# A change to a kernel

A Trainium2 kernel in Tile for eight cores. Each change is traced through the code before it is run; then its result is given, and at the end why.

## The inputs

From the reference program:

~~~python
D_MODEL = 1024
BATCH = 1
SEQ = 256
DEPTH = 2
CHUNK = 64
MIX_WIDTH = D_MODEL
N_MIXERS = 4
GROUP_WIDTH = MIX_WIDTH // N_MIXERS
POOL_WINDOWS = (2, 4, 8, 16)
POOL_GROUP = GROUP_WIDTH // len(POOL_WINDOWS)
SGU_HEADS = 4
SGU_BLOCK = 128
SGU_HEAD_DIM = GROUP_WIDTH // SGU_HEADS
LRU_BLOCKS = 4
LRU_BLOCK_DIM = GROUP_WIDTH // LRU_BLOCKS
CONV_WIDTH = 4
LRU_C = 8.0
HGRN_HEADS = 4
HGRN_HEAD_DIM = GROUP_WIDTH // HGRN_HEADS
N_IN_SLICES = 9
IN_WIDTH = N_IN_SLICES * GROUP_WIDTH
D_FF = 7 * D_MODEL // 2
N_EXPERTS = 8
TOP_K = 2
N_DENSE = (DEPTH + 1) // 2
N_MOE = DEPTH // 2
EPS = 1e-6
MIN_FORGET = 1e-30
kernel_name = 'hybrid_stream_block'
~~~

The reference program's inputs, by name, type and shape, before any split over the cores:

~~~text
x: bfloat16 [1, 256, 1024]
c: bfloat16 [1, 1024]
w_mod: bfloat16 [2, 1024, 6144]
b_mod: bfloat16 [2, 6144]
norm_mix: bfloat16 [2, 1024]
norm_ffn: bfloat16 [2, 1024]
norm_final: bfloat16 [1024]
w_in: bfloat16 [2, 1024, 2304]
w_out: bfloat16 [2, 1024, 1024]
pool_w: bfloat16 [2, 4, 64, 64]
pool_scale: bfloat16 [2, 256]
pool_out_norm: bfloat16 [2, 256]
sgu_ws: bfloat16 [2, 4, 128, 128]
sgu_b: bfloat16 [2, 4, 128]
sgu_out_norm: bfloat16 [2, 256]
conv_w: bfloat16 [2, 4, 256]
conv_b: bfloat16 [2, 256]
lru_wa: bfloat16 [2, 4, 64, 64]
lru_ba: bfloat16 [2, 256]
lru_wx: bfloat16 [2, 4, 64, 64]
lru_bx: bfloat16 [2, 256]
lru_lambda: bfloat16 [2, 256]
lru_out_norm: bfloat16 [2, 256]
hgrn_gamma: bfloat16 [2, 256]
hgrn_out_norm: bfloat16 [2, 256]
ffn_w1: bfloat16 [1, 1024, 3584]
ffn_w3: bfloat16 [1, 1024, 3584]
ffn_w2: bfloat16 [1, 3584, 1024]
router_w: bfloat16 [1, 1024, 8]
router_b: bfloat16 [1, 8]
moe_w1: bfloat16 [1, 8, 1024, 3584]
moe_w3: bfloat16 [1, 8, 1024, 3584]
moe_w2: bfloat16 [1, 8, 3584, 1024]
~~~

## The kernel

This version passes the check below. Parts that the changes do not touch are left out, as marked.

~~~python
import numpy as np
import ml_dtypes
import concourse.bass as bass
import concourse.tile as tile
from concourse import mybir
from concourse.dve_ops import TENSOR_MUL_SAT
BF = mybir.dt.bfloat16
F32 = mybir.dt.float32
AF = mybir.ActivationFunctionType
OP = mybir.AluOpType
G8 = [list(range(8))]
H4 = ("core_a", "core_b")
A8 = ("core_a", "core_b", "hbm")
EPS = 1e-6
def input_shard_spec():
    return {
        "w_mod": (None, None, A8),
        "b_mod": (None, A8),
        "w_out": (None, None, A8),
        "pool_w": (None, H4, None, None),
        "pool_scale": (None, H4),
        "sgu_ws": (None, H4, None, None),
# ... lines 23 to 38 left out
def _tables():
# ... lines 40 to 52 left out
    for L in (1, 2, 4, 8):
        lv.append((s // (2 * L) == t // (2 * L)) & (s % (2 * L) < L) & (t % (2 * L) >= L))
    for i, m in enumerate(lv):
        m6[:, i, :] = np.tile(m.astype(np.float32), (4, 1))
# ... lines 57 to 69 left out
    iot = np.tile(np.arange(1, 257, dtype=np.float32)[None, :], (128, 1))
# ... lines 71 to 74 left out
def kernel(tc, ins, outs):
    nc = tc.nc
    V, S, PE, GP, SP = nc.vector, nc.scalar, nc.tensor, nc.gpsimd, nc.sync
    ET = mybir.EngineType
    out = outs[0]
    cnp, pnp = _tables()
    ctab = nc.inline_tensor(cnp, name="ctab")
    ptab = nc.inline_tensor(pnp, name="ptab")
    NB = 14
    I32 = mybir.dt.int32
    with tc.sbuf_pool(name="cst", bufs=1) as cst, tc.sbuf_pool(name="wk", bufs=1) as wk, \
            tc.sbuf_pool(name="wt", bufs=1) as wp, tc.psum_pool(name="ps", bufs=8) as pp, \
            tc.manual_schedule(engines={ET.Activation, ET.PE, ET.DVE, ET.Pool}):
        def ps():
            return pp.tile([128, 512], F32, name="ps", tag="ps")
        def psb():
            return pp.tile([128, 1024], BF, name="psb", tag="ps")
        def t_(name, shape, dt=F32, pool=wk, **kw):
            return pool.tile(shape, dt, name=name, tag=kw.pop("tag", name), **kw)
        def c_(name, shape, dt=BF):
            return cst.tile(shape, dt, name=name, tag=name)
        gate = [None]
        def ld(out_, in_):
            d = SP.dma_start(out=out_, in_=in_)
            if gate[0] is not None:
                tc.add_manual_dep(d.ins, gate[0].ins.name,
                                  mybir.DependencyInfo(mybir.DependencyClass.Sync, mybir.DependencyReason.DATA),
                                  reason="pace the weight loads")
            return d
        def wtile(name, shape):
            return wp.tile(shape, BF, name=name, tag="mw", bufs=NB)
        def load_mod(l, mid=None):
            v = ins["w_mod"][l].rearrange("(k p) n -> p k n", p=128)
            w = [wtile(f"wm{l}{q}", [128, 8, 384]) for q in range(2)]
            for q in range(2):
                ld(w[q][:], v[:, :, q * 384:(q + 1) * 384])
                if mid is not None and q == 0:
                    mid()
            return w
# ... lines 114 to 117 left out
        GP.dma_start(out=c8[:], in_=ins["c"][0].rearrange("(k p) -> k p", p=128))
        con = c_("con", [128, cnp.shape[1]])
        S.dma_start(out=con[:, 0:128], in_=ctab[:, 0:128])
        vrow, prow = c_("vrow", [52, 128]), c_("prow", [34, 128])
        GP.memset(prow[:], 0.0)
        def vrows():
            SP.dma_start(out=vrow[0:12, :], in_=ins["b_mod"][:, :].rearrange("l (m p) -> (l m) p", p=128))
            SP.dma_start(out=vrow[12:28, :], in_=ins["norm_mix"][:, :].rearrange("l (k p) -> (l k) p", p=128))
            SP.dma_start(out=vrow[28:44, :], in_=ins["norm_ffn"][:, :].rearrange("l (k p) -> (l k) p", p=128))
            SP.dma_start(out=vrow[44:52, :], in_=ins["norm_final"][:].rearrange("(k p) -> k p", p=128))
        wm0 = load_mod(0, lambda: vrows())
# ... lines 129 to 141 left out
        FS = (5, 6, 3, 8, 4, 1)
        def load_wf(l, wf=None, parts=range(6)):
            wf = wf or wtile(f"wf{l}", [128, 8, 384])
            v = ins["w_in"][l].rearrange("(k p) n -> p k n", p=128)
            for i in parts:
                ld(wf[:, :, i * 64:(i + 1) * 64], v[:, :, bass.ds(FS[i] * 256 + sp_h * 64, 64)])
            return wf
        def load_wtk(l):
            wtk = wtile(f"wtk{l}", [128, 8, 384])
            v = ins["w_in"][l].rearrange("(k p) n -> p k n", p=128)
            ld(wtk[:, :, 0:256], v[:, :, 512:768])
            ld(wtk[:, :, 256:320], v[:, :, bass.ds(sp_h * 64, 64)])
            ld(wtk[:, :, 320:384], v[:, :, bass.ds(7 * 256 + sp_h * 64, 64)])
            return wtk
        def load_wout(l):
            w = t_("wo", [128, 8, 128], BF)
            v = ins["w_out"][l].rearrange("(m h q) n -> m q h n", m=4, q=64)
            for m in range(4):
                ld(w[(m % 2) * 64:(m % 2) * 64 + 64, m // 2::2, :], v[m])
            return w
        wf0 = load_wf(0, None, range(0, 3))
        SP.dma_start(out=prow[16:24, 0:64], in_=ins["conv_w"][:, :, :].rearrange("l k c -> (l k) c"))
        SP.dma_start(out=prow[26:28, 0:64], in_=ins["lru_ba"][:, :])
        SP.dma_start(out=prow[26:28, 64:128], in_=ins["lru_bx"][:, :])
        SP.dma_start(out=prow[28:30, 0:64], in_=ins["lru_lambda"][:, :])
        SP.dma_start(out=prow[30:32, 0:64], in_=ins["pool_scale"][:, :])
        for hf in range(2):
            SP.dma_start(out=prow[24:26, hf * 64:hf * 64 + 64], in_=ins["conv_b"][:, :])
            SP.dma_start(out=prow[32:34, hf * 64:hf * 64 + 64], in_=ins["hgrn_gamma"][:, :])
        for m, nme in enumerate(("pool_out_norm", "sgu_out_norm", "lru_out_norm", "hgrn_out_norm")):
            GP.dma_start(out=prow[(m // 2) * 8:(m // 2) * 8 + 8, (m % 2) * 64:(m % 2) * 64 + 64], in_=ins[nme][:, :].rearrange("l (h q) -> (l h) q", q=64))
        wtk0 = wtile("wtk0", [128, 8, 384])
        win = [(wf0, wtk0), None]
        def small(eng, tl, src):
            eng.dma_start(out=tl, in_=src)
        wax, ws = c_("wax", [64, 2, 128]), c_("ws", [128, 2, 128])
        small(GP, wax[:, :, 0:64], ins["lru_wa"][:, 0].rearrange("l i j -> i l j"))
        small(GP, wax[:, :, 64:128], ins["lru_wx"][:, 0].rearrange("l i j -> i l j"))
        small(GP, ws[:], ins["sgu_ws"][:, 0].rearrange("l t s -> t l s"))
        pw, sgb = c_("pw", [64, 2, 64]), c_("sgb", [1, 2, 128])
        gain, pm = c_("gain", [128, 2, 8]), c_("pm", [128, 2, 256])
        rw, rb = c_("rw", [128, 8, 8]), c_("rb", [1, 8])
        wo = [None, None]
        def later_loads():
            v = ins["w_in"][0].rearrange("(k p) n -> p k n", p=128)
            load_wf(0, wf0, range(3, 6))
            ld(con[:, 128:], ctab[:, 128:])
            ld(wtk0[:, :, 0:256], v[:, :, 512:768])
            ld(wtk0[:, :, 256:320], v[:, :, bass.ds(sp_h * 64, 64)])
            ld(wtk0[:, :, 320:384], v[:, :, bass.ds(7 * 256 + sp_h * 64, 64)])
            ld(pm[:], ptab[bass.ds(sp_h, 1)].rearrange("o p b t -> p (o b) t"))
            ld(pw[:], ins["pool_w"][:, 0].rearrange("l i j -> i l j"))
            ld(sgb[:], ins["sgu_b"][:, 0:1].rearrange("l o t -> o l t"))
        ones, ones64, RS1, xpad = c_("ones", [128, 128]), c_("ones64", [128, 64]), c_("RS1", [128, 256]), c_("xpad", [64, 259])
        zt = c_("zt", [128, 128])
        V.memset(ones[:], 1.0)
        V.memset(ones64[:], 1.0 / 64)
# ... lines 199 to 206 left out
        V.tensor_copy(id32[:], ident)
        def warm(n):
            p_ = ps()
            for _ in range(n):
                PE.matmul(p_[:], wz[:, 0:128], wz[:], start=True, stop=True)
        def rsq(dst, src, tmp):
            S.activation(tmp, src, AF.Ln, bias=EPS)
            S.activation(dst, tmp, AF.Exp, scale=-0.5)
        def sil2(dst, th, x):
            V.scalar_tensor_tensor(dst, th, 1.0, x, OP.add, OP.mult)
# ... lines 217 to 225 left out
        ssx = c_("ssx", [128, 2], F32)
        for b in range(2):
            junk = wk.tile([128, 1024], BF, name="junk", tag="sq")
# ... lines 229 to 231 left out
        cth = c_("cth", [128, 8], F32)
        S.activation(cth[:], cps[:, 0:8], AF.Tanh, scale=0.5)
        cact = c_("cact", [128, 8])
        sil2(cact[:], cth[:], cps[:, 0:8])
        S.preload_act_table_set("natural_log_exp_and_others")
        def collective(dst, src, **kw):
            with tc.collective(replica_groups=G8, shared_outs=[dst], sems=1) as cc:
                (r,) = cc.sems
                n = cc.remote_dma_broadcast_einops(dst, src, remote_sem=r, **kw)
                cc.wait_inc(r, n, acquire=[dst])
        def reduce_own(part, tag, meanwhile=None):
            got = t_("got" + tag, [128, 8, 256], BF, tag=tag)
            collective(got[:], part[:], rearrange="R p S t -> S p R t")
            if meanwhile is not None:
                meanwhile()
            p_ = ps()
            for r in range(8):
                PE.matmul(p_[:, 0:256], ident, got[:, r, :], start=(r == 0), stop=(r == 7))
            return p_
        mo_gate = []
        def do_mod(l, w):
            mp = ps()
            for m in range(6):
                for k in range(8):
                    PE.matmul(mp[:, m:m + 1], w[m // 3][:, k, (m % 3) * 128:(m % 3) * 128 + 128], cact[:, k:k + 1], start=(k == 0), stop=(k == 7))
            mo = c_(f"mo{l}", [128, 6], F32)
            mg = V.scalar_tensor_tensor(mo[:], mp[:, 0:6], 0.5, bmod[:, l, :], OP.mult, OP.add)
            mc = c_(f"mc{l}", [128, 8, 6], F32)
            mo_gate.append(mg)
            collective(mc[:], mo[:], repeat="R p m -> S p R m")
            return mc
        def mod_cols(l, mc):
            mcf = mc[:].rearrange("p r m -> p (r m)")
            gc = c_(f"gc{l}", [128, 2, 8], F32)
            V.scalar_tensor_tensor(gc[:, 0, :], mcf[:, 8:16], 1.0, nmix[:, l, :], OP.add, OP.mult)
            shb = c_(f"shb{l}", [128, 2, 8])
            V.tensor_copy(shb[:, 0, :], mcf[:, 0:8])
            i_ = V.tensor_copy(shb[:, 1, :], mcf[:, 24:32])
            V.scalar_tensor_tensor(gc[:, 1, :], mcf[:, 32:40], 1.0, nffn[:, l, :], OP.add, OP.mult)
            go = c_(f"go{l}", [128, 2], F32)
            V.tensor_copy(go[:, 0:1], mcf[:, bass.ds(v_pid + 16, 1)])
            V.tensor_copy(go[:, 1:2], mcf[:, bass.ds(v_pid + 40, 1)])
            return mcf, gc, shb, go, i_
        xown = c_("xown", [128, 256], F32)
        V.tensor_copy(xown[:], xall[:, bass.ds(v_pid, 1), 0:256].rearrange("p o t -> p (o t)"))
# ... lines 277 to 286 left out
        lbt, hc = c_("lbt", [128, 1], F32), c_("hc", [128, 4], F32)
        def derive_params():
            p_ = psb()
            PE.transpose(p_[:, 0:34], prow[:], ident[0:34, 0:34])
            V.tensor_copy(pcf[:], p_[:, 0:34])
            V.tensor_copy(gain[:].rearrange("p l (h a) -> p a l h", a=2), p_[:, 0:16].rearrange("p (a l h) -> p a l h", a=2, l=2))
            V.tensor_scalar(baxh[:], pcf[:, 26:28], 0.5, None, OP.mult)
        def derive_taps(l):
            for k in range(4):
                GP.tensor_scalar(cdg[:, l, k, :].rearrange("p (a c) -> p a c", a=2), ident[0:64, 0:64].unsqueeze(1).to_broadcast([64, 2, 64]), cvwf[:, l, k:k + 1], None, OP.mult)
        def derive_ws():
            for l in range(2):
                p_ = psb()
                PE.transpose(p_[:, 0:128], ws[:, l, :], ident)
                V.tensor_mul(wsT[:, l, :], p_[:, 0:128], tri)
        def derive_tanh():
            V.tensor_sub(lbt[:], gam[:, 1:2], gam[:, 0:1])
            S.activation(lbt[:], lbt[:], AF.Tanh, scale=0.5)
            V.tensor_scalar(hc[:, 0:1], lbt[:], -0.25, 0.25, OP.mult, OP.add)
            V.tensor_scalar(hc[:, 1:2], lbt[:], 0.25, 0.75, OP.mult, OP.add)
            V.tensor_scalar(hc[:, 2:3], lbt[:], 0.125, -0.125, OP.mult, OP.add)
            V.tensor_scalar(hc[:, 3:4], lbt[:], -0.125, 0.125, OP.mult, OP.add)
        def derive_log():
            V.scalar_tensor_tensor(la[:], lam, -1.0, lam, OP.mult, OP.min)
            S.activation(la[:], la[:], AF.Exp)
            S.activation(la[:], la[:], AF.Ln, bias=1.0)
            V.tensor_scalar(lamf[:], lam, 0.0, None, OP.min)
            V.tensor_sub(c2[:], lamf[:], la[:])
            V.tensor_scalar(c2[:], c2[:], 4.0, None, OP.mult)
            V.tensor_scalar(c16[:], c2[:], 2.0, None, OP.mult)
        def norm(ss):
            ln = wk.tile([128, 2], F32, name="nln", tag="nln", bufs=2)
            rs = wk.tile([128, 2], F32, name="nrs", tag="nrs", bufs=2)
            si = wk.tile([128, 2], BF, name="nsi", tag="nsi", bufs=2)
            S.activation(ln[:], ss, AF.Ln, scale=1.0 / 1024, bias=EPS)
            S.activation(rs[:], ln[:], AF.Exp, scale=-0.5)
            S.activation(si[:], ln[:], AF.Exp, scale=0.5)
            return rs, si
        def token_ss(xa):
            ss = wk.tile([128, 2], F32, name="nss", tag="nss", bufs=2)
            i_ = V.tensor_reduce(ss[:], xa[:, :, 256:260].bitcast(F32).rearrange("p r b -> p b r"), mybir.AxisListType.X, OP.add)
            return ss[:]
        def split_r(rs):
            rh = wk.tile([128, 2, 2], BF, name="nrh", tag="nrh", bufs=2)
            V.tensor_copy(rh[:, 0, :], rs[:])
            V.tensor_sub(rh[:, 1, :], rs[:], rh[:, 0, :])
            return rh
        def spread_r(rh):
            p_ = ps()
            for b in range(2):
                for i in range(2):
                    PE.matmul(p_[:, b * 128:(b + 1) * 128], rh[:, i, b:b + 1].to_broadcast([128, 128]), ident, start=(i == 0), stop=(i == 1))
            R_ = t_("R_", [128, 256])
            V.tensor_copy(R_[:], p_[:, 0:256])
            return R_
        def spread_s(si):
            p_ = ps()
            for b in range(2):
                PE.matmul(p_[0:1, b * 128:(b + 1) * 128], si[:, b:b + 1], ident, start=True, stop=True)
            srow = t_("srow", [1, 256], BF)
            S.copy(srow[:], p_[0:1, 0:256])
            return srow
        p_ = psb()
        PE.transpose(p_[:, 0:52], vrow[:], ident[0:52, 0:52])
        V.tensor_copy(vcf[:], p_[:, 0:52])
        mod = [None, None]
        mc0 = do_mod(0, wm0)
        gate[0] = mo_gate[0]
        PM = {}
        for L in (1, 2, 4, 8, 16, 32, 64):
            PM[L] = c_(f"PM{L}", [128, 2, 128], F32)
            GP.memset(PM[L][:], 1.0)
        later_loads()
        rs0, _si = norm(ssx[:])
        R0 = spread_r(split_r(rs0))
        R0b = t_("R0b", [128, 256], BF)
        S.copy(R0b[:], R0[:])
        xr0 = t_("xr0", [128, 8, 256], BF, tag="ys")
        for k in range(8):
            V.tensor_mul(xr0[:, k, :], xall[:, k, 0:256], R0b[:])
        derive_params()
        warm(10)
        derive_log()
        derive_taps(0)
        derive_taps(1)
        mod[0] = mod_cols(0, mc0)
        def gained(xa, g):
            xg = t_("xg", [128, 8, 256], BF)
            for k in range(8):
                V.tensor_scalar(xg[:, k, :], xa[:, k, 0:256], g[:, k:k + 1], None, OP.mult)
            return xg
        def bias_rows(sh, ws_):
            rows = []
            for i, w in enumerate(ws_):
                n = w.shape[2]
                p_ = ps()
                for k in range(8):
                    PE.matmul(p_[0:1, 0:n], sh[:, k:k + 1], w[:, k, :], start=(k == 0), stop=(k == 7))
                r_ = wk.tile([1, n], BF, name="brow", tag=f"brow{i}", bufs=1)
                S.copy(r_[:], p_[0:1, 0:n])
                rows.append(r_)
            return rows
        def share(psrc, g, at_x=None):
            xs_ = t_("xs", [128, 130])
            xs = xs_[:].bitcast(BF)
            V.scalar_tensor_tensor(xs[:, 0:256], psrc, g, xown[:], OP.mult, OP.add)
            sqx = t_("sqx", [128, 256], BF)
            V.tensor_mul(sqx[:], xs[:, 0:256], xs[:, 0:256])
# ... lines 395 to 404 left out
            warm(8)
            return xa
        moe = []
        def load_moe(cnt_):
            for _ in range(cnt_):
                i = len(moe)
                if i < 14:
                    w = wtile(f"mw{i}", [128, 2, 8, 256])
                    e, q = i // 7, i % 7
                    for n, nme in enumerate(("moe_w1", "moe_w3")):
                        ld(w[:, n], ins[nme][0, e].rearrange("(k p) n -> p k n", p=128)[:, :, q * 256:(q + 1) * 256])
                else:
                    w = wtile(f"mw{i}", [128, 14, 256])
                    q, e = (i - 14) // 2, (i - 14) % 2
                    for n in range(2):
                        ld(w[:, n * 7:n * 7 + 7, :], ins["moe_w2"][0, e].rearrange("(f p) n -> p f n", p=128)[:, n * 7:n * 7 + 7, q * 256:(q + 1) * 256])
                moe.append(w)
        def mixers(l, xa, ss, at_y=None, at_x=None, fill=lambda: None, filled=None):
            wf, wtk = win[l]
            mcf, gc, shb, go, _ = mod[l]
            if l == 0:
                xg = t_("xg", [128, 8, 256], BF)
                for k in range(8):
                    V.tensor_scalar(xg[:, k, :], xr0[:, k, :], gc[:, 0, k:k + 1], mcf[:, k:k + 1], OP.mult, OP.add)
            else:
                rs, si = norm(ss)
                xg = t_("xg", [128, 8, 256], BF)
                rh = None
                for k in range(8):
                    if k == 4:
                        rh = split_r(rs)
                    V.tensor_scalar(xg[:, k, :], xa[:, k, 0:256], gc[:, 0, k:k + 1], None, OP.mult)
            def feat(c0):
                p_ = ps()
                for k in range(8):
                    PE.matmul(p_[:, 0:256], wf[:, k, c0:c0 + 128], xg[:, k, :], start=(k == 0), stop=(l == 0 and k == 7))
                return p_
            def feat_bias(p_, c0):
                if l:
                    PE.matmul(p_[:, 0:256], brow[0][0:1, c0:c0 + 128], srow[0:1, :], start=False, stop=True)
            def toks(p_, b, ks):
                for k in ks:
                    PE.matmul(p_[:, 0:384], xg[:, k, b * 128:(b + 1) * 128], wtk[:, k, :], start=(k == 0), stop=(l == 0 and k == 7))
                if l and ks[-1] == 7:
                    PE.matmul(p_[:, 0:384], srow[0:1, b * 128:(b + 1) * 128], brow[1][0:1, :], start=False, stop=True)
            psC = feat(0)
            if l:
                srow = spread_s(si)
                R = spread_r(rh)
            feat_bias(psC, 0)
            psB = feat(128)
            feat_bias(psB, 128)
            S.preload_act_table_set("exp_and_others")
            thH = t_("thH", [128, 2, 128])
            Qr = t_("Qr", [128, 128])
            if l:
                vH = t_("vH", [128, 2, 128])
                for w in (1, 0):
                    for b in range(2):
                        V.tensor_mul(vH[b * 64:b * 64 + 64, w, :], psC[w * 64:w * 64 + 64, b * 128:(b + 1) * 128], R[w * 64:w * 64 + 64, b * 128:(b + 1) * 128])
                S.activation(thH[:], vH[:], AF.Tanh, scale=0.5)
                V.tensor_mul(xpad[:, 3:259], psB[0:64, 0:256], R[0:64, :])
                sil2(Qr[:], thH[:, 0, :], vH[:, 0, :])
            else:
                for w in (1, 0):
                    for b in range(2):
                        S.activation(thH[b * 64:b * 64 + 64, w, :], psC[w * 64:w * 64 + 64, b * 128:(b + 1) * 128], AF.Tanh, scale=0.5)
                V.tensor_copy(xpad[:, 3:259], psB[0:64, 0:256])
                for b in range(2):
                    sil2(Qr[b * 64:b * 64 + 64, :], thH[b * 64:b * 64 + 64, 0, :], psC[0:64, b * 128:(b + 1) * 128])
            Fp = t_("Fp", [128, 256])
            if l == 0:
                V.tensor_scalar(Fp[:, 0:128], thH[:, 1, :], 0.5, 0.5, OP.mult, OP.add)
            else:
                V.tensor_scalar(Fp[:, 0:128], thH[:, 1, :], hc[:, 0:1], hc[:, 1:2], OP.mult, OP.add)
            V.tensor_scalar(Fp[:, 0:128], Fp[:, 0:128], 1e-30, None, OP.max)
            P = {1: Fp[:, 0:128]}
            off, L = 128, 1
            def pm_fill(L):
                n = 64 // L
                pv = P[L].rearrange("p (n s) -> p n s", s=2)
                kv = PM[L][:, 0, :].rearrange("p (n s l) -> p n s l", s=2, l=L)
                qv = PM[L][:, 1, :].rearrange("p (n s l) -> p n s l", s=2, l=L)
                GP.tensor_copy(kv[:, :, 0, :], pv[:, :, 1:2].to_broadcast([128, n, L]))
                GP.tensor_copy(qv[:, :, 1, :], pv[:, :, 0:1].to_broadcast([128, n, L]))
            pm_fill(1)
            KQ = wk.tile([128, 2, 128], F32, name="KQ", tag="KQ", bufs=5)
            between = [lambda: V.tensor_mul(KQ[:, 1, :], Qr[:], P[1]),
                       lambda: V.tensor_scalar(KQ[:, 0, :], P[1], -0.5, 0.5, OP.mult, OP.add)]
            while L < 64:
                n = 64 // L
                P[2 * L] = Fp[:, off:off + n]
                pv = P[L].rearrange("p (n s) -> p n s", s=2)
                V.tensor_mul(P[2 * L], pv[:, :, 0], pv[:, :, 1])
                if between:
                    between.pop(0)()
                off += n
                L *= 2
                pm_fill(L)
            wos = t_("wos", [128, 8, 128], BF)
            GP.tensor_mul(wos[:], wo[l][:], gain[:, l, :].unsqueeze(2).to_broadcast([128, 8, 128]))
            if l:
                vg = t_("vg", [128, 256])
                V.tensor_mul(vg[64:128, :], psB[64:128, 0:256], R[64:128, :])
            psA = feat(256)
            feat_bias(psA, 256)
            psT = [ps(), ps()]
            toks(psT[0], 0, range(0, 2))
# ... lines 513 to 517 left out
            xcb = t_("xcb", [64, 256], BF)
            S.activation(xcb[:], psX[0:64, 0:256], AF.Identity, bias=cvbf[0:64, l:l + 1])
            S.activation(xc2[64:128, :], psX[64:128, 0:256], AF.Identity, bias=cvbf[64:128, l:l + 1])
            thg = t_("thg", [128, 256])
            S.activation(thg[64:128, :], vg[64:128, :] if l else psB[64:128, 0:256], AF.Tanh, scale=0.5)
            psG = ps()
            PE.matmul(psG[:, 0:256], wax[:, l, :], xcb[:], start=True, stop=True)
            thG = t_("thG", [128, 256])
            S.activation(thG[:], psG[:, 0:256], AF.Tanh, scale=0.5, bias=baxh[:, l:l + 1])
            aa = t_("aa", [64, 256])
            S.activation(aa[:], thG[0:64, :], AF.Exp, scale=c2[:, l:l + 1], bias=c2[:, l:l + 1])
            st = t_("st", [64, 256])
            S.activation(st[:], thG[0:64, :], AF.Exp, scale=c16[:, l:l + 1], bias=c16[:, l:l + 1])
            S.preload_act_table_set("gelu_apprx_tanh_and_others")
            psS, psF = [ps(), ps()], (psX[:, 256:384], psG[:, 256:384])
            def diag(idx, Kt, Qt):
                for b in range(2):
                    for qd in range(4):
                        c0 = qd * 32
                        PE.matmul(psS[b][c0:c0 + 32, idx * 32:idx * 32 + 32], Kt[b * 64:b * 64 + 64, c0:c0 + 32],
                                  Qt[b * 64:b * 64 + 64, c0:c0 + 32], start=True, stop=True)
            def off_blocks(L, KQ):
                for b in range(2):
                    for c0 in range(0, 128, 2 * L):
                        PE.matmul(psF[b][c0:c0 + L, c0 + L:c0 + 2 * L], KQ[b * 64:b * 64 + 64, 0, c0:c0 + L],
                                  KQ[b * 64:b * 64 + 64, 1, c0 + L:c0 + 2 * L], start=True, stop=True)
            def up(L):
                nk = wk.tile([128, 2, 128], F32, name="KQ", tag="KQ", bufs=5)
                V.tensor_mul(nk[:], KQ[:], PM[L][:])
                return nk
            for b in range(2):
                PE.matmul(psF[b], zt[b * 64:b * 64 + 64, :], zt[b * 64:b * 64 + 64, :], start=True, stop=True)
            diag(0, KQ[:, 0, :], Qr)
            diag(1, KQ[:, 0, :], KQ[:, 1, :])
            KQ = up(1)
            toks(psT[1], 1, range(0, 3))
            diag(2, KQ[:, 0, :], KQ[:, 1, :])
            KQ = up(2)
            toks(psT[1], 1, range(3, 6))
            uu = t_("uu", [128, 256])
            if l:
                vA = t_("vA", [128, 256])
                V.tensor_mul(vA[:], psA[:, 0:256], R[:])
            vf = t_("vf", [128, 2, 256])
            tok = t_("tok", [128, 2, 128], BF)
            S.activation(vf[:, 0, :], psT[0][:, 0:256], AF.Gelu_apprx_tanh, scale=rs[:, 0:1] if l else 1.0)
            S.activation(tok[:, 0, :], psT[0][:, 256:384], AF.Copy, scale=rs[:, 0:1] if l else 1.0)
            S.activation(uu[:], vA[:] if l else psA[:, 0:256], AF.Gelu_apprx_tanh)
            diag(3, KQ[:, 0, :], KQ[:, 1, :])
            KQ = up(4)
            toks(psT[1], 1, range(6, 8))
            S.activation(vf[:, 1, :], psT[1][:, 0:256], AF.Gelu_apprx_tanh, scale=rs[:, 1:2] if l else 1.0)
            S.activation(tok[:, 1, :], psT[1][:, 256:384], AF.Copy, scale=rs[:, 1:2] if l else 1.0)
            diag(4, KQ[:, 0, :], KQ[:, 1, :])
            og = t_("og", [128, 256])
            sil2(og[64:128, :], thg[64:128, :], vg[64:128, :] if l else psB[64:128, 0:256])
            KQ = up(8)
            off_blocks(16, KQ)
            KQ = up(16)
            off_blocks(32, KQ)
            sm = t_("sm", [128, 2, 5, 32])
            for b in range(2):
                V.tensor_mul(sm[:, b], psS[b][:, 0:160].rearrange("p (l t) -> p l t", l=5), m5)
            KQ = up(32)
            sr = t_("sr", [128, 2, 32])
            V.tensor_reduce(sr[:], sm[:].rearrange("p b l t -> p b t l"), mybir.AxisListType.X, OP.add)
            Sd = t_("Sd", [128, 2, 4, 32], BF)
            V.tensor_mul(Sd[:], qm.unsqueeze(1).to_broadcast([128, 2, 4, 32]), sr[:].unsqueeze(2).to_broadcast([128, 2, 4, 32]))
            gx = t_("gx", [64, 256])
            sil2(gx[:], thG[64:128, :], xc2[64:128, :])
            V.tensor_scalar(st[:], st[:], 1.0, 1.0, OP.min, OP.subtract)
            off_blocks(64, KQ)
            Sf = t_("Sf", [128, 2, 128], BF)
            for b in range(2):
                S.copy(Sf[:, b, :], psF[b])
            S.preload_act_table_set("natural_log_exp_and_others")
            Kx, Qx = t_("Kx", [64, 128]), t_("Qx", [64, 128])
            V.tensor_mul(Qx[:], KQ[64:128, 1, :], PM[64][64:128, 1, :])
            V.tensor_mul(Kx[:], KQ[0:64, 0, :], PM[64][0:64, 0, :])
            for _ in range(3):
                fill()
            ps3 = ps()
            PE.matmul(ps3[:, 0:128], Kx[:], Qx[:], start=True, stop=True)
            s3 = t_("s3", [128, 128], BF)
            V.tensor_copy(s3[:], ps3[:, 0:128])
            y2 = t_("y2", [128, 2, 256], BF)
            psD = ps()
            for b in range(2):
                PE.matmul(psD[0:64, 0:256], tok[:, b, 0:64], pm[:, b, :], start=(b == 0), stop=(b == 1))
            psO = ps()
            for b in range(2):
                oo = psO[64:128, b * 128:(b + 1) * 128]
                vt = tok[:, b, 64:128]
                PE.matmul(oo, vt, Sd[:, b].rearrange("p q t -> p (q t)"), start=True, stop=False)
                PE.matmul(oo, vt, Sf[:, b, :], start=False, stop=(b == 0))
                if b == 1:
                    PE.matmul(oo, tok[:, 0, 64:128], s3[:], start=False, stop=True)
            if l == 0:
                derive_ws()
            mv = t_("mv", [128, 2, 2])
            for b in range(2):
                bs = wk.tile([128, 6], F32, name="bs", tag="bs", bufs=2)
                V.bn_stats(bs[:], vf[:, b, :])
                V.bn_aggr(mv[:, b, :], bs[:])
            dT = t_("dT", [64, 256], BF)
            V.tensor_copy(dT[:], psD[0:64, 0:256])
            sqo = t_("sqo", [128, 256], BF)
            S.activation(sqo[64:128, :], psO[64:128, 0:256], AF.Square)
            S.activation(st[:], st[:], AF.Ln, scale=-0.25, bias=1e-37)
            S.activation(st[:], st[:], AF.Exp, scale=0.5)
            rsq(mv[:, :, 1], mv[:, :, 1], mv[:, :, 1])
            psN = ps()
            PE.matmul(psN[64:128, 0:256], ones64[64:128, :], sqo[64:128, :], start=True, stop=True)
            rso = t_("rso", [128, 256])
            rsq(rso[64:128, :], psN[64:128, 0:256], rso[64:128, :])
            psP = ps()
            PE.matmul(psP[0:64, 0:256], pw[:, l, :], dT[:], start=True, stop=True)
            S.activation(y2[0:64, 0, :], psP[0:64, 0:256], AF.Copy, scale=pscf[:, l:l + 1])
            V.scalar_tensor_tensor(og[64:128, :], psO[64:128, 0:256], 0.5, og[64:128, :], OP.mult, OP.mult)
            V.tensor_mul(gx[:], gx[:], st[:])
            hh = t_("hh", [64, 256])
            V.tensor_tensor_scan(hh[:], aa[:], gx[:], 0.0, OP.mult, OP.add)
            GP.tensor_mul(y2[0:64, 1, :], uu[0:64, :], hh[:])
            for _ in range(3):
                fill()
            vn = t_("vn", [128, 2, 64], BF)
            psZ = ps()
            for b in range(2):
                V.tensor_scalar(vn[:, b, :], vf[:, b, bass.ds(v_h * 64, 64)], mv[:, b, 0:1], mv[:, b, 1:2], OP.subtract, OP.mult)
                zz = psZ[64:128, b * 128:(b + 1) * 128]
                PE.matmul(zz, ones[0:1, 0:64], sgb[:, l, :], start=True, stop=False)
# ... lines 649 to 653 left out
            if l == 0:
                ld(f2[:], ins["ffn_w2"][0].rearrange("(f p) n -> p f n", p=112))
                load_moe(1)
            else:
                load_moe(2)
            yg = t_("yg", [128, 8, 256], BF)
            collective(yg[:], ysd[:], repeat="R p t -> S p R t")
            if filled is not None:
                filled()
            after = at_y() if at_y is not None else None
            warm(6 if l == 0 else 9)
            sq = t_("sq", [128, 8, 256], BF)
            V.tensor_mul(sq[:, 0:8:2, :], yg[:, 0:8:2, :], yg[:, 0:8:2, :])
            S.activation(sq[0:64, 1:8:2, :], yg[0:64, 1:8:2, :], AF.Square)
            if after is not None:
                after()
            RS0 = t_("RS0", [128, 256], BF)
            for j in range(2):
                p_ = ps()
                if j == 0:
# ... lines 674 to 676 left out
                    rsq(RS0[:], p_[:, 0:256], rl[:])
                else:
                    for hh_ in range(4):
                        PE.matmul(p_[0:64, 0:256], blk[0:64, 0:64], sq[0:64, 2 * hh_ + 1, :], start=(hh_ == 0), stop=(hh_ == 3))
# ... lines 681 to 689 left out
            return share(psY[:, 0:256], go[:, 0:1], at_x)
        def reduce_share(part, go, at_rs, at_x):
            p_ = reduce_own(part, "sq", at_rs)
            return share(p_[:, 0:256], go[:, 1:2], at_x)
# ... lines 694 to 696 left out
        for w in (f1t, f3t):
            GP.memset(w[:, 3584:3600], 0.0)
        f1, f3 = (w[:, 0:3584].rearrange("p (k n) -> p k n", k=8) for w in (f1t, f3t))
        f2 = wtile("f2", [112, 4, 1024])
        ld(f1[:], ins["ffn_w1"][0].rearrange("(k p) n -> p k n", p=128))
        ld(f3[:], ins["ffn_w3"][0].rearrange("(k p) n -> p k n", p=128))
        brow = [None, None]
        fb = []
        late = {}
        def fb_fill():
            if not fb:
                fb.extend([ps(), 0])
            p_, n = fb
            i, f = n // 4, n % 4
            for k in range(8):
                PE.matmul(p_[:, n:n + 1], (f1t, f3t)[i][:, k * 448 + f * 112:k * 448 + f * 112 + 128], mod[0][2][:, 1, k:k + 1], start=(k == 0), stop=(k == 7))
            fb[1] += 1
        fbc = c_("fbc", [112, 8], F32)
        def at_y0():
            fb_fill()
            while fb[1] < 8:
                fb_fill()
            return lambda: V.tensor_copy(fbc[:], fb[0][0:112, 0:8])
        def mod_fill():
            if "mp" not in late:
                late["mp"], late["m"] = ps(), 0
            m = late["m"]
            if m == 6:
                return
            for k in range(8):
                PE.matmul(late["mp"][:, m:m + 1], wm1[m // 3][:, k, (m % 3) * 128:(m % 3) * 128 + 128], cact[:, k:k + 1], start=(k == 0), stop=(k == 7))
            late["m"] = m + 1
        def mod_send():
            mo = c_("mo1", [128, 6], F32)
            V.scalar_tensor_tensor(mo[:], late["mp"][:, 0:6], 0.5, bmod[:, 1, :], OP.mult, OP.add)
            late["mc"] = c_("mc1", [128, 8, 6], F32)
            collective(late["mc"][:], mo[:], repeat="R p m -> S p R m")
        xa = mixers(0, xall, ssx[:], at_y=at_y0, fill=mod_fill, filled=mod_send)
        mcf, gc, shb, go, _ = mod[0]
        ss = token_ss(xa)
        rs, _si = norm(ss)
        xg = gained(xa, gc[:, 1, :])
        rh = split_r(rs)
        win[1] = (load_wf(1), load_wtk(1))
        small(SP, rw[:], ins["router_w"][0].rearrange("(k p) e -> p k e", p=128))
        small(SP, rb[:], ins["router_b"][:, :])
# ... lines 743 to 746 left out
        R = None
        pf = []
        for f in range(4):
# ... lines 750 to 754 left out
            if f == 0:
                R = spread_r(rh)
            vv = wk.tile([112, 2, 256], BF, name="vv", tag="vv", bufs=2)
            V.tensor_mul(vv[:], p_[0:112, :].rearrange("p (i t) -> p i t", i=2), R[0:112, 0:256].unsqueeze(1).to_broadcast([112, 2, 256]))
            s_ = wk.tile([112, 256], BF, name="sil", tag="sil", bufs=2)
            S.activation(s_[:], vv[:, 0, :], AF.Silu, bias=fbc[:, f:f + 1])
            V.scalar_tensor_tensor(hid[:, f, :], vv[:, 1, :], fbc[:, 4 + f:5 + f], s_[:], OP.add, OP.mult)
        mod[1] = mod_cols(1, late["mc"])
# ... lines 763 to 793 left out
        def at_rs():
            brow[:] = bias_rows(mod[1][2][:, 0, :], win[1])
        xa = reduce_share(part, go, at_rs, prep_router)
        ss = token_ss(xa)
        load_moe(5)
        xa = mixers(1, xa, ss)
        mcf, gc, shb, go, _ = mod[1]
        ss = token_ss(xa)
        rs, _si = norm(ss)
# ... lines 803 to 819 left out
        def turn_x(b):
            p_ = psb()
            for k in range(8):
                PE.transpose(p_[:, k * 128:(k + 1) * 128], xa[:, k, b * 128:(b + 1) * 128], ident)
            pt.append(p_)
# ... lines 825 to 839 left out
        def onehot(e):
            for b in range(2):
                V.tensor_scalar(Pm[:, e, b, :], iot, rk[:, b, e:e + 1], None, OP.is_equal)
        rpe, rs_, rv, rx = [], [], [], []
        def counts(e, which):
            for eng, lst in which:
                n_ = eng.value_load(cnt[0:1, e:e + 1], min_val=1, max_val=256)
                r_ = eng.shape_register(e)
                eng.move_shape([r_], [[(1, n_)]])
                lst.append(r_)
        hg = [t_("hg0", [128, 8, 256], BF, tag="xg"), t_("hg1", [128, 8, 256], BF, tag="ys")]
        def gather(e):
            for k in range(8):
                p_ = ps()
                for b in range(2):
                    PE.matmul(p_[:, 0:256].shape_from_register(rpe[e]), xtok[:, b, k * 128:(k + 1) * 128], Pm[:, e, b, :].shape_from_register(rpe[e]), start=(b == 0), stop=(b == 1))
                if k % 2:
                    S.activation(hg[e][:, k, :].shape_from_register(rs_[e]), p_[:, 0:256].shape_from_register(rs_[e]), AF.Identity, scale=gc[:, 1, k:k + 1], bias=mcf[:, 24 + k:25 + k])
                else:
                    V.tensor_scalar(hg[e][:, k, :].shape_from_register(rv[e]), p_[:, 0:256].shape_from_register(rv[e]), gc[:, 1, k:k + 1], mcf[:, 24 + k:25 + k], OP.mult, OP.add)
# ... lines 860 to 886 left out
        for e in range(2):
            for f in range(14):
# ... lines 889 to 893 left out
                s_ = wk.tile([128, 256], BF, name="silm", tag="silm", bufs=2)
# ... lines 895 to 912 left out
        def stage2(dp):
            for e in range(2):
                w = moe[14 + dp * 2 + e]
                for d in (2 * dp, 2 * dp + 1):
                    p_ = ps()
                    for f in range(14):
                        PE.matmul(p_[:, 0:256].shape_from_register(rpe[e]), w[:, f, (d % 2) * 128:(d % 2) * 128 + 128],
                                  hid[f][:, e, :].shape_from_register(rpe[e]), start=(f == 0), stop=(f == 13))
                    if d % 2:
                        V.tensor_copy(yf[e][:, d, :].shape_from_register(rv[e]), p_[:, 0:256].shape_from_register(rv[e]))
                    else:
                        S.activation(yf[e][:, d, :].shape_from_register(rs_[e]), p_[:, 0:256].shape_from_register(rs_[e]), AF.Copy)
        def turn(dp):
            p_ = psb()
            yt = t_(f"yt{dp}", [128, 2, 4, 128], BF, tag=("hid0", "wos")[dp % 2])
            for i in range(2):
                for eh in range(4):
                    c0 = (i * 4 + eh) * 128
                    PE.transpose(p_[:, c0:c0 + 128], yf[eh // 2][:, 2 * dp + i, (eh % 2) * 128:(eh % 2) * 128 + 128], ident)
            V.tensor_copy(yt[:, 0], p_[:, 0:512].rearrange("p (h t) -> p h t", h=4))
            S.copy(yt[:, 1], p_[:, 512:1024].rearrange("p (h t) -> p h t", h=4))
            return yt
        def scatter(dp, yt):
            p_ = ps()
            for i in range(2):
                for n, eh in enumerate((0, 2, 1, 3)):
                    e, hf = eh // 2, eh % 2
                    o_, c_m = p_[:, i * 256:(i + 1) * 256], Cm[:, e, hf, :]
                    if hf:
                        o_, c_m = o_.shape_from_register(rx[e]), c_m.shape_from_register(rx[e])
                    PE.matmul(o_, yt[:, i, eh, :], c_m, start=(n == 0), stop=(n == 3))
            (V.tensor_copy if dp % 2 else S.copy)(part[:, 2 * dp:2 * dp + 2, :], p_[:].rearrange("p (k t) -> p k t", k=2))
# ... lines 945 to 969 left out
        xa = t_("xall", [128, 8, 130])
        collective(xa[:], xs_[:], repeat="R p t -> S p R t")
        xa = xa[:].bitcast(BF)
        rs, _si = norm(token_ss(xa))
# ... lines 974 to 981 left out
~~~

## The check

Each version is built for the chip and then run in the instruction-level simulator with its race detector on. The run must end, and the outputs must be finite and agree with the reference within bounds. A version can fail by a data race, a semaphore race, a deadlock, NaN or inf, wrong values, a read of memory that it has not written, or a refusal by the build. The simulator fills memory that was never written with NaN and refuses most reads of bytes that still belong to an earlier tile. Tile gives a tile its slot at its first write; tiles of one tag take their slots in the order in which the code first writes them, while other ready work may be reordered; a deadlock over slots is found when the kernel is built.

## Change 1, to the kernel above

~~~diff
--- before.py
+++ after.py
@@ -159,7 +159,6 @@
             for m in range(4):
                 ld(w[(m % 2) * 64:(m % 2) * 64 + 64, m // 2::2, :], v[m])
             return w
-        wf0 = load_wf(0, None, range(0, 3))
         SP.dma_start(out=prow[16:24, 0:64], in_=ins["conv_w"][:, :, :].rearrange("l k c -> (l k) c"))
         SP.dma_start(out=prow[26:28, 0:64], in_=ins["lru_ba"][:, :])
         SP.dma_start(out=prow[26:28, 64:128], in_=ins["lru_bx"][:, :])
@@ -168,6 +167,7 @@
         for hf in range(2):
             SP.dma_start(out=prow[24:26, hf * 64:hf * 64 + 64], in_=ins["conv_b"][:, :])
             SP.dma_start(out=prow[32:34, hf * 64:hf * 64 + 64], in_=ins["hgrn_gamma"][:, :])
+        wf0 = load_wf(0, None, range(0, 3))
         for m, nme in enumerate(("pool_out_norm", "sgu_out_norm", "lru_out_norm", "hgrn_out_norm")):
             GP.dma_start(out=prow[(m // 2) * 8:(m // 2) * 8 + 8, (m % 2) * 64:(m % 2) * 64 + 64], in_=ins[nme][:, :].rearrange("l (h q) -> (l h) q", q=64))
         wtk0 = wtile("wtk0", [128, 8, 384])
@@ -185,10 +185,10 @@
         def later_loads():
             v = ins["w_in"][0].rearrange("(k p) n -> p k n", p=128)
             load_wf(0, wf0, range(3, 6))
-            ld(con[:, 128:], ctab[:, 128:])
             ld(wtk0[:, :, 0:256], v[:, :, 512:768])
             ld(wtk0[:, :, 256:320], v[:, :, bass.ds(sp_h * 64, 64)])
             ld(wtk0[:, :, 320:384], v[:, :, bass.ds(7 * 256 + sp_h * 64, 64)])
+            ld(con[:, 128:], ctab[:, 128:])
             ld(pm[:], ptab[bass.ds(sp_h, 1)].rearrange("o p b t -> p (o b) t"))
             ld(pw[:], ins["pool_w"][:, 0].rearrange("l i j -> i l j"))
             ld(sgb[:], ins["sgu_b"][:, 0:1].rearrange("l o t -> o l t"))
@@ -249,9 +249,11 @@
                 PE.matmul(p_[:, 0:256], ident, got[:, r, :], start=(r == 0), stop=(r == 7))
             return p_
         mo_gate = []
-        def do_mod(l, w):
+        def do_mod(l, w, mid):
             mp = ps()
             for m in range(6):
+                if m == 3:
+                    mid()
                 for k in range(8):
                     PE.matmul(mp[:, m:m + 1], w[m // 3][:, k, (m % 3) * 128:(m % 3) * 128 + 128], cact[:, k:k + 1], start=(k == 0), stop=(k == 7))
             mo = c_(f"mo{l}", [128, 6], F32)
@@ -260,10 +262,12 @@
             mo_gate.append(mg)
             collective(mc[:], mo[:], repeat="R p m -> S p R m")
             return mc
-        def mod_cols(l, mc):
+        def mod_cols(l, mc, first=None):
             mcf = mc[:].rearrange("p r m -> p (r m)")
             gc = c_(f"gc{l}", [128, 2, 8], F32)
             V.scalar_tensor_tensor(gc[:, 0, :], mcf[:, 8:16], 1.0, nmix[:, l, :], OP.add, OP.mult)
+            if first is not None:
+                first(mcf, gc)
             shb = c_(f"shb{l}", [128, 2, 8])
             V.tensor_copy(shb[:, 0, :], mcf[:, 0:8])
             i_ = V.tensor_copy(shb[:, 1, :], mcf[:, 24:32])
@@ -306,10 +310,11 @@
             V.tensor_scalar(hc[:, 1:2], lbt[:], 0.25, 0.75, OP.mult, OP.add)
             V.tensor_scalar(hc[:, 2:3], lbt[:], 0.125, -0.125, OP.mult, OP.add)
             V.tensor_scalar(hc[:, 3:4], lbt[:], -0.125, 0.125, OP.mult, OP.add)
-        def derive_log():
+        def derive_log_a():
             V.scalar_tensor_tensor(la[:], lam, -1.0, lam, OP.mult, OP.min)
             S.activation(la[:], la[:], AF.Exp)
             S.activation(la[:], la[:], AF.Ln, bias=1.0)
+        def derive_log_b():
             V.tensor_scalar(lamf[:], lam, 0.0, None, OP.min)
             V.tensor_sub(c2[:], lamf[:], la[:])
             V.tensor_scalar(c2[:], c2[:], 4.0, None, OP.mult)
@@ -350,30 +355,32 @@
         PE.transpose(p_[:, 0:52], vrow[:], ident[0:52, 0:52])
         V.tensor_copy(vcf[:], p_[:, 0:52])
         mod = [None, None]
-        mc0 = do_mod(0, wm0)
+        R0b = t_("R0b", [128, 256], BF)
+        def mid():
+            R0 = spread_r(split_r(norm(ssx[:])[0]))
+            S.copy(R0b[:], R0[:])
+        mc0 = do_mod(0, wm0, mid)
         gate[0] = mo_gate[0]
-        PM = {}
-        for L in (1, 2, 4, 8, 16, 32, 64):
-            PM[L] = c_(f"PM{L}", [128, 2, 128], F32)
-            GP.memset(PM[L][:], 1.0)
         later_loads()
-        rs0, _si = norm(ssx[:])
-        R0 = spread_r(split_r(rs0))
-        R0b = t_("R0b", [128, 256], BF)
-        S.copy(R0b[:], R0[:])
+        derive_params()
+        derive_log_a()
         xr0 = t_("xr0", [128, 8, 256], BF, tag="ys")
         for k in range(8):
             V.tensor_mul(xr0[:, k, :], xall[:, k, 0:256], R0b[:])
-        derive_params()
-        warm(10)
-        derive_log()
+        derive_log_b()
         derive_taps(0)
-        derive_taps(1)
-        mod[0] = mod_cols(0, mc0)
+        PM = {}
+        for L in (1, 2, 4, 8, 16, 32, 64):
+            PM[L] = c_(f"PM{L}", [128, 2, 128])
+            GP.memset(PM[L][:], 1.0)
+        warm(8)
         def gained(xa, g):
             xg = t_("xg", [128, 8, 256], BF)
             for k in range(8):
-                V.tensor_scalar(xg[:, k, :], xa[:, k, 0:256], g[:, k:k + 1], None, OP.mult)
+                if k in (5, 7):
+                    S.activation(xg[:, k, :], xa[:, k, 0:256], AF.Copy, scale=g[:, k:k + 1])
+                else:
+                    V.tensor_scalar(xg[:, k, :], xa[:, k, 0:256], g[:, k:k + 1], None, OP.mult)
             return xg
         def bias_rows(sh, ws_):
             rows = []
@@ -421,19 +428,27 @@
                 moe.append(w)
         def mixers(l, xa, ss, at_y=None, at_x=None, fill=lambda: None, filled=None):
             wf, wtk = win[l]
-            mcf, gc, shb, go, _ = mod[l]
+            xg = t_("xg", [128, 8, 256], BF)
             if l == 0:
-                xg = t_("xg", [128, 8, 256], BF)
-                for k in range(8):
-                    V.tensor_scalar(xg[:, k, :], xr0[:, k, :], gc[:, 0, k:k + 1], mcf[:, k:k + 1], OP.mult, OP.add)
+                def first(mcf, gc):
+                    for k in range(8):
+                        if k in (3, 5, 7):
+                            S.activation(xg[:, k, :], xr0[:, k, :], AF.Identity, scale=gc[:, 0, k:k + 1], bias=mcf[:, k:k + 1])
+                        else:
+                            V.tensor_scalar(xg[:, k, :], xr0[:, k, :], gc[:, 0, k:k + 1], mcf[:, k:k + 1], OP.mult, OP.add)
+                mod[0] = mod_cols(0, mc0, first)
+                mcf, gc, shb, go, _ = mod[l]
             else:
+                mcf, gc, shb, go, _ = mod[l]
                 rs, si = norm(ss)
-                xg = t_("xg", [128, 8, 256], BF)
                 rh = None
                 for k in range(8):
                     if k == 4:
                         rh = split_r(rs)
-                    V.tensor_scalar(xg[:, k, :], xa[:, k, 0:256], gc[:, 0, k:k + 1], None, OP.mult)
+                    if k in (5, 7):
+                        S.activation(xg[:, k, :], xa[:, k, 0:256], AF.Copy, scale=gc[:, 0, k:k + 1])
+                    else:
+                        V.tensor_scalar(xg[:, k, :], xa[:, k, 0:256], gc[:, 0, k:k + 1], None, OP.mult)
             def feat(c0):
                 p_ = ps()
                 for k in range(8):
@@ -456,7 +471,7 @@
             feat_bias(psB, 128)
             S.preload_act_table_set("exp_and_others")
             thH = t_("thH", [128, 2, 128])
-            Qr = t_("Qr", [128, 128])
+            Qr = t_("Qr", [128, 128], BF)
             if l:
                 vH = t_("vH", [128, 2, 128])
                 for w in (1, 0):
@@ -488,7 +503,7 @@
                 GP.tensor_copy(kv[:, :, 0, :], pv[:, :, 1:2].to_broadcast([128, n, L]))
                 GP.tensor_copy(qv[:, :, 1, :], pv[:, :, 0:1].to_broadcast([128, n, L]))
             pm_fill(1)
-            KQ = wk.tile([128, 2, 128], F32, name="KQ", tag="KQ", bufs=5)
+            KQ = wk.tile([128, 2, 128], BF, name="KQ", tag="KQ", bufs=5)
             between = [lambda: V.tensor_mul(KQ[:, 1, :], Qr[:], P[1]),
                        lambda: V.tensor_scalar(KQ[:, 0, :], P[1], -0.5, 0.5, OP.mult, OP.add)]
             while L < 64:
@@ -542,7 +557,7 @@
                         PE.matmul(psF[b][c0:c0 + L, c0 + L:c0 + 2 * L], KQ[b * 64:b * 64 + 64, 0, c0:c0 + L],
                                   KQ[b * 64:b * 64 + 64, 1, c0 + L:c0 + 2 * L], start=True, stop=True)
             def up(L):
-                nk = wk.tile([128, 2, 128], F32, name="KQ", tag="KQ", bufs=5)
+                nk = wk.tile([128, 2, 128], BF, name="KQ", tag="KQ", bufs=5)
                 V.tensor_mul(nk[:], KQ[:], PM[L][:])
                 return nk
             for b in range(2):
@@ -579,6 +594,9 @@
             for b in range(2):
                 V.tensor_mul(sm[:, b], psS[b][:, 0:160].rearrange("p (l t) -> p l t", l=5), m5)
             KQ = up(32)
+            Kx, Qx = t_("Kx", [64, 128], BF), t_("Qx", [64, 128], BF)
+            V.tensor_mul(Qx[:], KQ[64:128, 1, :], PM[64][64:128, 1, :])
+            V.tensor_mul(Kx[:], KQ[0:64, 0, :], PM[64][0:64, 0, :])
             sr = t_("sr", [128, 2, 32])
             V.tensor_reduce(sr[:], sm[:].rearrange("p b l t -> p b t l"), mybir.AxisListType.X, OP.add)
             Sd = t_("Sd", [128, 2, 4, 32], BF)
@@ -591,15 +609,19 @@
             for b in range(2):
                 S.copy(Sf[:, b, :], psF[b])
             S.preload_act_table_set("natural_log_exp_and_others")
-            Kx, Qx = t_("Kx", [64, 128]), t_("Qx", [64, 128])
-            V.tensor_mul(Qx[:], KQ[64:128, 1, :], PM[64][64:128, 1, :])
-            V.tensor_mul(Kx[:], KQ[0:64, 0, :], PM[64][0:64, 0, :])
             for _ in range(3):
                 fill()
             ps3 = ps()
             PE.matmul(ps3[:, 0:128], Kx[:], Qx[:], start=True, stop=True)
+            mv = t_("mv", [128, 2, 2])
+            for b in range(2):
+                bs = wk.tile([128, 6], F32, name="bs", tag="bs", bufs=2)
+                V.bn_stats(bs[:], vf[:, b, :])
+                V.bn_aggr(mv[:, b, :], bs[:])
             s3 = t_("s3", [128, 128], BF)
             V.tensor_copy(s3[:], ps3[:, 0:128])
+            if l == 0:
+                derive_ws()
             y2 = t_("y2", [128, 2, 256], BF)
             psD = ps()
             for b in range(2):
@@ -612,20 +634,13 @@
                 PE.matmul(oo, vt, Sf[:, b, :], start=False, stop=(b == 0))
                 if b == 1:
                     PE.matmul(oo, tok[:, 0, 64:128], s3[:], start=False, stop=True)
-            if l == 0:
-                derive_ws()
-            mv = t_("mv", [128, 2, 2])
-            for b in range(2):
-                bs = wk.tile([128, 6], F32, name="bs", tag="bs", bufs=2)
-                V.bn_stats(bs[:], vf[:, b, :])
-                V.bn_aggr(mv[:, b, :], bs[:])
             dT = t_("dT", [64, 256], BF)
             V.tensor_copy(dT[:], psD[0:64, 0:256])
-            sqo = t_("sqo", [128, 256], BF)
-            S.activation(sqo[64:128, :], psO[64:128, 0:256], AF.Square)
             S.activation(st[:], st[:], AF.Ln, scale=-0.25, bias=1e-37)
             S.activation(st[:], st[:], AF.Exp, scale=0.5)
             rsq(mv[:, :, 1], mv[:, :, 1], mv[:, :, 1])
+            sqo = t_("sqo", [128, 256], BF)
+            S.activation(sqo[64:128, :], psO[64:128, 0:256], AF.Square)
             psN = ps()
             PE.matmul(psN[64:128, 0:256], ones64[64:128, :], sqo[64:128, :], start=True, stop=True)
             rso = t_("rso", [128, 256])
@@ -638,7 +653,7 @@
             hh = t_("hh", [64, 256])
             V.tensor_tensor_scan(hh[:], aa[:], gx[:], 0.0, OP.mult, OP.add)
             GP.tensor_mul(y2[0:64, 1, :], uu[0:64, :], hh[:])
-            for _ in range(3):
+            for _ in range(3 + 4):
                 fill()
             vn = t_("vn", [128, 2, 64], BF)
             psZ = ps()
@@ -661,7 +676,7 @@
             if filled is not None:
                 filled()
             after = at_y() if at_y is not None else None
-            warm(6 if l == 0 else 9)
+            warm(9)
             sq = t_("sq", [128, 8, 256], BF)
             V.tensor_mul(sq[:, 0:8:2, :], yg[:, 0:8:2, :], yg[:, 0:8:2, :])
             S.activation(sq[0:64, 1:8:2, :], yg[0:64, 1:8:2, :], AF.Square)
@@ -713,7 +728,6 @@
             fb[1] += 1
         fbc = c_("fbc", [112, 8], F32)
         def at_y0():
-            fb_fill()
             while fb[1] < 8:
                 fb_fill()
             return lambda: V.tensor_copy(fbc[:], fb[0][0:112, 0:8])
@@ -722,6 +736,7 @@
                 late["mp"], late["m"] = ps(), 0
             m = late["m"]
             if m == 6:
+                fb_fill()
                 return
             for k in range(8):
                 PE.matmul(late["mp"][:, m:m + 1], wm1[m // 3][:, k, (m % 3) * 128:(m % 3) * 128 + 128], cact[:, k:k + 1], start=(k == 0), stop=(k == 7))
~~~

### Trace

1. Hunks in order.
 - `wf0 = load_wf(0, None, range(0, 3))` moves below the SP loads of `prow`.
 - `ld(con[:, 128:], ...)` moves below the three `wtk0` loads.
 - `do_mod` takes `mid` and calls it at m == 3, while `mp` is open.
 - `mod_cols` takes `first` and calls it after `gc[:, 0, :]` is written.
 - `derive_log` splits into `_a` and `_b`.
 - The prologue: norm, `R0` and `R0b` move into `mid`. `derive_params` moves up. `PM` tiles become BF and are set later. `warm(10)` becomes `warm(8)`. `derive_taps(1)` and `mod[0] = mod_cols(0, mc0)` disappear there.
 - `gained` and layer 1's `xg` send k = 5, 7 to ScalarE. Layer 0 sends 3, 5, 7 and calls `mod_cols` inside `mixers`.
 - `Qr`, `KQ`, `Kx`, `Qx` become BF, and `Kx`, `Qx` move up.
 - `mv`, `derive_ws` and `sqo` change position.
 - The second fill loop runs 7 times. `mod_fill` at m == 6 calls `fb_fill`. `at_y0` loses one call, and the warm after the broadcast is 9 in both layers.

2. Loads. At `load_wf(0, ...)`, `gate[0]` is still None in both places, so no dependency changes. `wf0` is first written before `wtk0`, which `later_loads` writes, so the tag "mw" keeps its order. `con[:, 128:]` is a later DMA; its readers wait on it through tile dependencies. The transposes use `ident`, whose columns are those of the separate early load `con[:, 0:128]`, as `derive_params` needs.

3. `mid` inside `do_mod`. Does the new PSUM tile disturb `mp`? At m = 0, 1, 2 eight matmuls each finish columns 0 to 2. Then `spread_r` takes another `ps()`, which is another bank of the eight. Columns 3 to 5 then run with their own `start=(k == 0)`. The PSUM page says `first_mm` clears bits, not data, so finished columns keep their sums. The chain is ScalarE Ln, Exp, then VectorE `split_r`, then PE, then VectorE `R_`, then ScalarE `R0b`. Each link waits only on earlier issue: `ssx` is filled before `do_mod`, and VectorE reaches `mo` after `R_`. No cycle. `R0b` is allocated before `mid` writes it, and `xr0` reads it afterwards.

4. Prologue parameters. `derive_params()` transposes `prow` and writes `pcf`; `derive_log_a` then uses `lam`. `c2` needs `la`, which `_a` finishes on ScalarE before `_b` subtracts it on VectorE. `lamf`, `c2`, `c16` have the same writers as before. All `PM` keys exist before the first `pm_fill`, and the memsets precede the copies on GpSimd with tile dependencies between.

5. The removed calls. `mod[0] = mod_cols(...)` reappears in `mixers` under `if l == 0`. Where does `derive_taps(1)` reappear? The helper is
 `GP.tensor_scalar(cdg[:, l, k, :].rearrange(...), ident..., cvwf[:, l, k:k + 1], None, OP.mult)`
 for k = 0 to 3. With l = 0 it writes `cdg[:, 0, 0..3, :]`, 128 columns each. The after side of the prologue reads `derive_log_b()`, `derive_taps(0)`, then `PM = {}`. No added line in any hunk contains `derive_taps`. So the only printed writer of `cdg[:, 1, :, :]` is gone.

6. Is `cdg[:, 1]` read? `mixers` runs twice: `xa = mixers(0, ...)` and `xa = mixers(1, xa, ss)`. In each, `xpad[:, 3:259]` is filled from `psB`, and `psX` is read as the convolution: `S.activation(xcb[:], psX[0:64, 0:256], AF.Identity, bias=cvbf[0:64, l:l + 1])`. The matmuls filling `psX` lie in left-out lines 513 to 517, which the diff does not touch. The taps hold a diagonal matrix per layer and offset, 64 rows by two copies of 64 columns, which fits `psX[0:64]` and `psX[64:128]` both being used. With l = 1 those matmuls take the layer 1 taps. A second call in left-out lines would make the passing code compute the same taps twice; the printed pair `derive_taps(0)`, `derive_taps(1)` argues against that. A left-out memset over `cdg` would be redundant, since every column is written by the helper. The layer 1 read therefore meets bytes with no writer, which the simulator fills with NaN.

7. ScalarE's share of `xg`. `AF.Copy` with `scale=rs[:, 0:1]` and `AF.Identity` with `scale=gc[...]`, `bias=mcf[...]` already occur in the kernel with such operands. `gc[:, 0, :]` is written one line before `first(mcf, gc)`, and `mcf` views `mc`. `feat` on PE waits for all eight slices. ScalarE needs only VectorE's `gc`, so no loop forms.

8. BF operands. `diag(0, KQ[:, 0, :], Qr)` has both sides BF, as have `diag(1)` onward, `off_blocks`, and `Kx` with `Qx`. `up` multiplies BF by BF. `Qx` reads `KQ[64:128]` and `PM[64][64:128]`, both starting at partition 64, so the two inputs share a quadrant. `KQ` does not change between `up(32)` and the old place of `Kx`, so the move keeps the value. Rounding in the product chain costs accuracy of bf16 order; `Sf` and `Sd`, which the scores become, were bf16 already.

9. Fills. Layer 0 runs three fills (m = 0, 1, 2), then seven: m = 3, 4, 5, then four `fb_fill` calls with n = 0 to 3. `mod[0][2]` exists by then, and `f1t`, `f3t` and their loads precede the `mixers` call. The last slice of f = 3, k = 7 ends at 3136 + 336 + 128 = 3600, inside the memset tail. `at_y0` does n = 4 to 7. PSUM: at the first `fb_fill`, `late["mp"]` is held. The others of the eight (`psO`, `psP`, `psN`, `psD`) have their readers already issued on ScalarE and VectorE. `fb` is released by `after()`. No slot cycle shows.

10. The moved `mv` reads `vf`, written by ScalarE before it. `derive_ws` takes one slot after `ps3`, and `psD` follows. Both are covered by dependencies.

11. Weighing. The prologue and layer 0 appear sound, and precision is a minor risk. The one fault follows from a dropped line: `cdg[:, 1]` loses its writer, and layer 1's convolution needs it on every schedule. It would show as an unwritten read, with NaN in `psX` as its close relative. The forecast is a failure by reading memory never written.

Verdict before the run: it reads memory that it has not written, or goes out of bounds (chance of passing: 6 in 100).

### Result

The version read memory that it had not written, or went out of bounds.

~~~text
concourse.bass_interp.WorkerFailure: Worker process crashed during simulation: 1 (exit code 1), 2 (exit code 1), 3 (exit code 1), 4 (exit code 1), 5 (exit code 1), 6 (exit code 1), 7 (exit code 1), 8 (exit code 1)
Worker 1 raised RuntimeError: Attempt to read data for sbuf tensor cdg_211 (id: 39) accessed memory that's uninitialized
(The other workers' errors are in this exception's `raised`, and on stderr.)
~~~

## Trying a fix

Steps 5 and 6 found this fault: the sbuf tensor `cdg_211` of the message is `cdg`, and the change dropped `derive_taps(1)`, the printed writer of `cdg[:, 1]`. The call must return before `mixers`; after the `PM` memsets it keeps the new GpSimd order.

~~~diff
--- before.py
+++ after.py
@@ -374,4 +374,5 @@
             PM[L] = c_(f"PM{L}", [128, 2, 128])
             GP.memset(PM[L][:], 1.0)
+        derive_taps(1)
         warm(8)
         def gained(xa, g):
~~~

The four GpSimd writes fill both column halves of `cdg[:, 1]` before either layer's convolution, and `derive_params` already stands earlier in the code. No tile or semaphore is added, so space and slots stay the same. What remains is a second fault that the crash hid: the bf16 score products could miss the bounds. That looks unlikely. Chance of passing: 87 in 100.

The patched version passed the check.

The run confirms that the missing layer 1 call was the whole fault for the check; the patched version was not run on a chip. The patch cures it and keeps the change. The four GpSimd instructions stand before layer 0's `pm_fill`, as they did in the kernel before the change. "The call must return before `mixers`" is too strict: a place on GpSimd within layer 0, such as after the `wos` product, also precedes layer 1's convolution.

## Why change 1 failed

The rule that decides it comes from the message and the check: most reads of SBUF bytes that no instruction wrote are refused, this one of `cdg` among them. Before the change, the prologue's pair of calls, one per layer, gave every tap its writer before `mixers` first ran. A chip would be harmed too (not run): if the left-out matmuls into `psX` are the reader, layer 1's convolution would take whatever bytes SBUF held as its taps.

The trace in hindsight. Steps 5 and 6 decided it. Step 6 rests on left-out lines for the matmuls that read the taps and for the absence of another writer; the patch, which writes only the layer 1 half, shows which bytes were missing. That the reader is the matmuls into `psX` stays an inference. The patched version still has the bf16 `KQ` chain, the moved `mid`, the ScalarE share of `xg` and the seven fills, so the doubts of steps 3, 7, 8 and 9 close for the check. Step 10 miscounts: `derive_ws` calls `psb()` once for each of two layers, so it takes two tiles of the tag "ps", not one slot. Step 9's list of the eight is short by the same two and by `ps3`, whose readers are also issued before the first `fb_fill`. Step 7 says that ScalarE needs only `gc`, but in layer 0 it also reads `xr0` and `mcf`. None of these slips touches the forecast, and the patched version has the same code at all three places.

To carry over. When a change breaks up a prologue and moves its setup calls, match each removed call with an added one for every index it was called with, here the layer in `derive_taps(l)`, and look for the reader of the index left without a writer.
